# A change to a kernel

A Trainium2 kernel in Tile. Each change is traced through the code before it is run; then its result is given, and at the end why.

## The inputs

From the reference program:

~~~python
D_MODEL = 1024
BATCH = 1
SEQ = 512
DEPTH = 2
N_MEM = 256
GROUP_WIDTH = 512
D_MIX = 4 * GROUP_WIDTH
NORM_EPS = 1e-6
RET_HEADS = 4
RET_HEAD_DIM = 128
RET_CHUNK = 128
ROPE_BASE = 10000.0
SSD_HEADS = 8
SSD_HEAD_DIM = 64
SSD_GROUPS = 2
SSD_STATE = 128
SSD_CONV = 4
SSD_CHUNK = 128
SSD_BC = SSD_GROUPS * SSD_STATE
SSD_CONV_DIM = GROUP_WIDTH + 2 * SSD_BC
SSD_NORM_GROUP = GROUP_WIDTH // SSD_GROUPS
DT_MIN = 1e-3
DT_MAX = 1e-1
A_INIT_MIN = 1.0
A_INIT_MAX = 16.0
SB_HEADS = 4
SB_HEAD_DIM = 128
SB_BLOCK = 128
MEM_HEADS = 4
MEM_HEAD_DIM = 128
IN_SIZES = (GROUP_WIDTH, GROUP_WIDTH, GROUP_WIDTH, GROUP_WIDTH,
            SSD_CONV_DIM, GROUP_WIDTH, SSD_HEADS,
            GROUP_WIDTH, GROUP_WIDTH, GROUP_WIDTH, GROUP_WIDTH,
            GROUP_WIDTH, GROUP_WIDTH)
D_IN = sum(IN_SIZES)
kernel_name = 'hymba_style_ret_ssd_stickbreak_mem'
_drawn_inputs = setup_inputs
def setup_inputs(seed: int = 0) -> dict:
    key = jax.random.key(seed)
    ks = jax.random.split(key, 14)
    f32 = jnp.float32
    def gain(k, shape):
        return 1.0 + 0.02 * jax.random.normal(k, shape, f32)
    dt0 = jnp.exp(jax.random.uniform(ks[7], (DEPTH, SSD_HEADS), f32, math.log(DT_MIN), math.log(DT_MAX)))
    return {
        'x': jax.random.normal(ks[0], (BATCH, SEQ, D_MODEL), f32),
        'mem': jax.random.normal(ks[1], (BATCH, N_MEM, D_MODEL), f32),
        'pre_norm_g': gain(ks[2], (DEPTH, D_MODEL)),
        'post_norm_g': gain(ks[3], (DEPTH, D_MODEL)),
        'w_in': jax.random.normal(ks[4], (DEPTH, D_MODEL, D_IN), f32) * D_MODEL ** -0.5,
        'conv_w': jax.random.normal(ks[5], (DEPTH, SSD_CONV, SSD_CONV_DIM), f32) * SSD_CONV ** -0.5,
        'conv_b': 0.02 * jax.random.normal(ks[6], (DEPTH, SSD_CONV_DIM), f32),
        'dt_bias': dt0 + jnp.log(-jnp.expm1(-dt0)),
        'a_log': jnp.log(jax.random.uniform(ks[8], (DEPTH, SSD_HEADS), f32, A_INIT_MIN, A_INIT_MAX)),
        'd_skip': gain(ks[9], (DEPTH, SSD_HEADS)),
        'ssd_norm_g': gain(ks[10], (DEPTH, GROUP_WIDTH)),
        'mem_norm_g': gain(ks[11], (DEPTH, D_MODEL)),
        'w_mem_kv': jax.random.normal(ks[12], (DEPTH, D_MODEL, 2 * GROUP_WIDTH), f32) * D_MODEL ** -0.5,
        'w_out': jax.random.normal(ks[13], (DEPTH, D_MIX, D_MODEL), f32) * D_MIX ** -0.5,
    }
def setup_inputs(seed=0):
    import zlib
    import numpy as np
    out = dict(_drawn_inputs(seed))
    spreads = {}
    factors = {'post_norm_g': 2.747, 'd_skip': 5.026, 'ssd_norm_g': 3.499, 'mem_norm_g': 8.0}
    for name, (base, spread) in spreads.items():
        noise = np.random.default_rng([zlib.crc32(name.encode()), seed]).standard_normal(out[name].shape)
        drawn = base * np.exp(spread * noise) if base else spread * noise
        out[name] = jnp.asarray(drawn.astype(out[name].dtype))
    for name, factor in factors.items():
        out[name] = (out[name] * factor).astype(out[name].dtype)
    return out
~~~

## The kernel

This version passes the check below. Parts that the changes do not touch are left out, as marked.

~~~python
import math
import numpy as np
import concourse.bass as bass
import concourse.tile as tile
from concourse import mybir
F32 = mybir.dt.float32
F32R = mybir.dt.float32r
BF16 = mybir.dt.bfloat16
AF = mybir.ActivationFunctionType
ALU = mybir.AluOpType
AX = mybir.AxisListType
DEPTH = 2
P = 128
SEQ = 512
NT = SEQ // P
D = 1024
KC = D // P
D_IN = 6664
N_MEM = 256
HEADS = 4
HD = 128
GW = 512
EPS = 1e-6
SCALE = HD ** -0.5
NEG = -1e30
SSD_H = 8
RET_Q, RET_K, RET_V, RET_G = 0, 512, 1024, 1536
XBC, ZG, DTC = 2048, 3072, 3584
SB_Q, SB_K, SB_V, SB_G = 3592, 4104, 4616, 5128
MEM_Q, MEM_G = 5640, 6152
RET_ROW, SSD_ROW, SB_ROW, MEM_ROW = 0, 512, 1024, 1536
OUT_ROWS = [MEM_ROW + P * i for i in range(4)] + [SB_ROW + P * i for i in range(4)] \
    + [RET_ROW + P * i for i in range(4)] + [SSD_ROW + P * i for i in range(4)]
OUT_KEYS = [("mem", i) for i in range(4)] + [("sb", i) for i in range(4)] \
    + [("ret", i) for i in range(4)] + [("ssd", i) for i in range(4)]
def layer_blocks():
    def pairs(cols):
        return [("b", "w_in", cols[i:i + 2]) for i in range(0, len(cols), 2)]
# ... lines 39 to 56 left out
BLOCKS = layer_blocks()
NBLK = len(BLOCKS)
SUBW = 1024
SUBD = 4 * (256 + SSD_H)
def block_width(b):
    return 2 * (SUBD if BLOCKS[b % NBLK][0] == "d" else SUBW)
def pack_weights(w_in, w_mem_kv, w_out):
    src = {"w_in": w_in, "w_mem_kv": w_mem_kv, "w_out": w_out}
# ... lines 65 to 84 left out
NPAR = 8 * 4 + 8 + 32 + 32 + 4 + 4 + 8
PO = dict(convw=0, convb=32, dtb=40, alog=72, dskip=104, ssdg=108, memg=112)
def pack_params(conv_w, conv_b, dt_bias, a_log, d_skip, ssd_norm_g, mem_norm_g):
    out = np.empty((P, DEPTH, NPAR), np.float32)
    for l in range(DEPTH):
        o = out[:, l]
        o[:, 0:32] = conv_w[l].reshape(4, 8, P).transpose(2, 1, 0).reshape(P, 32)
        o[:, 32:40] = conv_b[l].reshape(8, P).T
        o[:, 40:72] = np.repeat(dt_bias[l], 4)[None]
        o[:, 72:104] = np.repeat(a_log[l], 4)[None]
        o[:, 104:108] = np.repeat(d_skip[l], 64).reshape(4, P).T
        o[:, 108:112] = ssd_norm_g[l].reshape(4, P).T
        o[:, 112:120] = mem_norm_g[l].reshape(8, P).T
    return out
def features_first(t):
    return np.ascontiguousarray(t.T.reshape(KC, P, -1).transpose(1, 0, 2).reshape(P, -1))
CO = dict(ident=0, tri=128, ones=256, neg=384, cos=512, sin=1024, ginv=1536, reps=1552)
NCON = 1552 + 64
RP, RJ = 32, 16
# ... lines 104 to 121 left out
class Pair:
    def __init__(self, K, cols=512, tag="s"):
        h, l = K.new(cols, F32R, tag), K.new(cols, F32R, tag)
        self.h, self.l, self.hf = h[:], l[:], h[:].bitcast(F32)
def v3(ap, a):
    return ap.rearrange("p (a b) -> p a b", a=a)
class Builder:
    SLOTS = {"s": 33, "y": 16, "r": 9}
    SMALL = 48
    SKEW = 2
    def __init__(self, tc, pools, args, taps=None):
        self.tc, self.nc = tc, tc.nc
        self.a = args
        self.taps = taps or {}
        self.fix, self.slots, self.small, self.wp, self.ps, self.dr = pools
        self.n = self.unit = 0
        self.todo, self.tanhs = [], []
        self.C = self.fixed(NCON + DEPTH * NPAR, F32, "consts")
# ... lines 140 to 145 left out
    def warm_up(self):
        self.nc.gpsimd.memset(self.b16[:], 0.0)
        b = self.mx()
        for _ in range(42):
            self.mm(b[:, 0:2 * P], self.b16[:, 0:P], self.b16[:], True, True)
    def name(self, s):
        self.n += 1
        return f"{s}{self.n}"
    def fixed(self, cols, dt, tag):
        return self.fix.tile([P, cols], dt, tag=tag, name=tag)
    def new(self, cols=512, dt=F32, tag="s"):
        assert cols <= 512
        return self.slots.tile([P, cols], dt, tag=tag, name=self.name(tag), bufs=self.SLOTS[tag])
    def buf(self, cols=512, tag="s"):
        return self.new(cols, F32, tag)[:]
    def defer(self, units, f, *a):
        self.todo.append((self.unit + units, len(self.todo), f, a))
    def tick(self, n=1):
        for _ in range(n):
            self.unit += 1
            while True:
                due = [x for x in self.todo if x[0] <= self.unit]
                if not due:
                    break
                x = min(due, key=lambda x: x[0])
                self.todo.remove(x)
                x[2](*x[3])
    def tiny(self, cols):
        assert cols <= 32
        return self.small.tile([P, cols], F32, tag="t", name=self.name("t"))[:]
    def pj(self):
        return self.ps.tile([P, 512], F32, tag="pj", name=self.name("pj"))[:]
    def mx(self):
        return self.ps.tile([P, 512], F32, tag="mx", name=self.name("mx"))[:]
    def con(self, name, n, parts=P):
        return self.C[:parts, CO[name]:CO[name] + n]
    def par(self, l, name, i, n=1):
        o = NCON + l * NPAR + PO[name] + i
        return self.C[:, o:o + n]
    def tap(self, name, ap):
        if name in self.taps:
            self.nc.sync.dma_start(self.taps[name], ap)
    NOSYNC = mybir.DependencyInfo(mybir.DependencyClass.NoSync, mybir.DependencyReason.DATA)
    def exp_ln_phase(self):
        self.ld = self.nc.scalar.preload_act_table_set("natural_log_exp_and_others").ins
        for i in self.tanhs:
            self.tc.add_manual_dep(self.ld, i.name, self.NOSYNC)
        self.tanhs = []
    def act1(self, out, in_, func, **k):
        i = self.nc.scalar.activation(out, in_, func, **k)
        self.tc.add_manual_dep(i.ins, self.ld.name, self.NOSYNC)
        return i
    def tanh(self, out, in_, **k):
        self.tanhs.append(self.nc.scalar.activation(out, in_, AF.Tanh, **k).ins)
    def packed(self, widths, cls):
        tiles, out = [], []
        for w in widths:
            t = next((t for t in tiles if t[1] + w <= 512), None)
            if t is None:
                t = [cls(), 0]
                tiles.append(t)
            out.append((t[0], slice(t[1], t[1] + w)))
            t[1] += w
        return out
    def pairs_packed(self, widths):
        return [(p.h[:, c], p.l[:, c], p.hf[:, c]) for p, c in self.packed(widths, lambda: Pair(self))]
    def mm(self, out, lhsT, rhs, start, stop):
        return self.nc.tensor.matmul(out, lhsT, rhs, start=start, stop=stop)
    def mm3(self, out, ah, al, bh, bl, start, stop):
        self.mm(out, ah, bh, start, False)
        self.mm(out, ah, bl, False, False)
        self.last_mm = self.mm(out, al, bh, False, stop)
    def split(self, src, h, l, hf):
        i = self.nc.scalar.copy(h, src)
        self.nc.vector.tensor_sub(l, src, hf)
        return i
    def pair(self, src, tag="s"):
        p = Pair(self, 512, tag)
        self.split(src, p.h, p.l, p.hf)
        return p
    NSUB = 5
    NRAW = 2
    def w_init(self):
        self.raw, self.sub = {}, {}
        self.nsubs = 2 * DEPTH * NBLK
        self.w_dma = self.w_off = self.w_split = self.w_cur = 0
        self.starting = True
    def w_prefetch(self, upto=None):
        if self.starting and upto is None:
            return
        while self.w_split < (upto or min(self.nsubs, self.w_cur + self.NSUB)):
            k = self.w_split
            self.w_load(k // 2)
            n = block_width(k // 2) // 2
            h, l = (self.wp.tile([P, SUBD], F32R, tag=t, name=self.name(t), bufs=self.NSUB)[:, :n] for t in ("wh", "wl"))
            src = self.raw[k // 2][:, (k % 2) * n:(k % 2 + 1) * n]
            for c in ((slice(0, n),) if k else (slice(0, n // 2), slice(n // 2, n))):
                self.w_last = self.split(src[:, c], h[:, c], l[:, c], h[:, c].bitcast(F32))
            self.sub[k] = (h, l)
            self.w_split += 1
            if k % 2:
                del self.raw[k // 2]
                self.w_load(k // 2 + self.NRAW)
    def w_load(self, b):
        while self.w_dma <= min(b, DEPTH * NBLK - 1):
            n = block_width(self.w_dma)
            r = self.wp.tile([P, 2 * SUBD], F32, tag="raw", name=self.name("raw"), bufs=self.NRAW)
            src = self.a["wts"][self.w_off:self.w_off + P * n].rearrange("(p n) -> p n", p=P)
            parts = (4, 2)[self.w_dma] if self.w_dma < 2 else 1
            for i in range(parts):
                c = slice(i * n // parts, (i + 1) * n // parts)
                self.nc.scalar.dma_start(r[:, c], src[:, c])
                if parts == 4 and i == 1:
                    self.mem_load(self.nc.scalar, (2, 3))
            self.raw[self.w_dma] = r
            self.w_dma += 1
            self.w_off += P * n
    def w_take(self, a):
        h, l = self.sub.pop(self.w_cur)
        self.w_cur += 1
        return v3(h, a), v3(l, a)
    def proj_b(self, x=None, n=SEQ):
        self.tick()
        xh, xl = x or self.hk
        wh, wl = self.w_take(KC)
        out = self.pj()[:, :n]
        if self.starting:
            for kc in range(KC):
                self.mm(out, wh[:, kc], xh(kc), kc == 0, False)
                self.mm(out, wh[:, kc], xl(kc), False, False)
            for kc in range(KC):
                self.last_mm = self.mm(out, wl[:, kc], xh(kc), False, kc == KC - 1)
            return out
        for kc in range(KC):
            self.mm3(out, wh[:, kc], wl[:, kc], xh(kc), xl(kc), kc == 0, kc == KC - 1)
        self.w_prefetch()
        return out
    def proj_a(self, x=None, nt=NT, extra=0):
        self.tick(2)
        xh, xl = x or self.hk
        n = 256 + extra
        per = 1 if extra else 2
        banks = [self.mx() if t > 1 or self.starting else self.pj() for t in range(nt // per)]
        for s in range(2):
            wh, wl = self.w_take(4)
            for t in range(nt):
                out = banks[t // per][:, n * (t % per):n * (t % per) + n]
                ts = slice(P * t, P * t + P)
                for j in range(4):
                    kc = 4 * s + j
                    self.mm3(out, xh(kc)[:, ts], xl(kc)[:, ts], wh[:, j], wl[:, j],
                             kc == 0 and t % per == 0, kc == KC - 1 and t % per == per - 1)
            self.w_prefetch()
        return banks
    def with_eps(self, s):
        self.nc.gpsimd.tensor_scalar(out=s, in0=s, scalar1=EPS, scalar2=None, op0=ALU.add)
    def rstd(self, a, b):
        r = self.tiny(1)
        self.nc.gpsimd.tensor_tensor(out=r, in0=a, in1=b, op=ALU.add)
        self.nc.gpsimd.tensor_tensor(out=r, in0=r, in1=self.mhalf[:, 0:1], op=ALU.pow)
        return r
    def normed(self, x, gB):
        nc = self.nc
        ss = self.tiny(2)
        hn = [self.buf(), self.buf()]
        for i in range(2):
            nc.scalar.activation(hn[i], x[i], AF.Square, scale=1.0 / 32.0, accum_out=ss[:, i:i + 1])
            if i == 0:
                self.with_eps(ss[:, 0:1])
        r = self.rstd(ss[:, 0:1], ss[:, 1:2])
        for i in range(2):
            nc.vector.scalar_tensor_tensor(out=hn[i], in0=x[i], scalar=r, in1=gB[i], op0=ALU.mult, op1=ALU.mult)
        return hn
    def transposed(self, hn, out):
        first = None
        for i in range(2):
            b = self.mx()
            for j in range(4):
                x = self.nc.tensor.transpose(b[:, P * j:P * j + P], hn[i][:, P * j:P * j + P], self.con("ident", P))
                first = first or x
            out(4 * i, b)
        return first
    def prenorm(self, x, gB, t):
        return self.turned(self.normed(x, gB), t)
    def turned(self, hn, t):
        ts = slice(P * t, P * t + P)
        H, HF, L = v3(self.hTh[:], KC), v3(self.hTh[:].bitcast(F32), KC), v3(self.hTl[:], KC)
        def out(k, b):
            ks = slice(k, k + 4)
            self.split(v3(b, 4), H[:, ks, ts], L[:, ks, ts], HF[:, ks, ts])
        return self.transposed(hn, out)
    def mem_load(self, queue, chunks):
        for i in chunks:
            self.mraw[i] = self.buf()
            queue.dma_start(self.mraw[i], self.a["memT"][:, 512 * i:512 * i + 512])
    def mem_tiles(self):
        ps = self.mp = [Pair(self) for _ in range(4)]
        def xk(which):
            return lambda kc: v3(getattr(ps[kc // 2], which), 2)[:, kc % 2]
        self.mx_ = (xk("h"), xk("l"))
        self.kT, self.mv = [], []
    def mem_pairs(self, l, i):
        nc, ps = self.nc, self.mp
        for kc in (2 * i, 2 * i + 1):
            p, s, g = ps[kc // 2], slice(256 * (kc % 2), 256 * (kc % 2) + 256), self.par(l, "memg", kc)
            m = self.mraw[kc // 2][:, s]
            nc.scalar.activation(p.h[:, s], m, AF.Copy, scale=g)
            nc.vector.scalar_tensor_tensor(out=p.l[:, s], in0=m, scalar=g, in1=p.hf[:, s], op0=ALU.mult, op1=ALU.subtract)
    def squares(self, raws, acc=None):
        nc = self.nc
        for x in raws:
            q = self.buf()
            nc.scalar.activation(q, x, AF.Square, scale=1.0 / 32.0)
            if acc is None:
                acc = q
            else:
                nc.gpsimd.tensor_tensor(out=acc, in0=acc, in1=q, op=ALU.add)
        return acc
    def col_rstd(self, sq, r):
        b = self.mx()
        for t in range(2):
            for i in range(2):
                self.mm(b[:, t:t + 1], sq[:, 256 * i + P * t:256 * i + P * t + P], self.con("ones", 1), i == 0, i == 1)
        self.nc.vector.tensor_scalar(out=r, in0=b[:, :2], scalar1=EPS, scalar2=None, op0=ALU.add)
        self.nc.gpsimd.tensor_tensor(out=r, in0=r, in1=self.mhalf[:, :2], op=ALU.pow)
    def to_rows(self, r, n):
        d = self.buf(P * n)
        for t in range(n):
            self.nc.vector.tensor_scalar(out=d[:, P * t:P * t + P], in0=self.con("ident", P), scalar1=r[:, t:t + 1],
                                         scalar2=None, op0=ALU.mult)
        b = self.mx()[:, :P * n]
        self.mm(b, self.con("ones", P), d, True, True)
        return b
    def mem_k(self, h):
        if h % 2 == 0:
            self.kT.append(Pair(self, 512, "y"))
        return self.proj_b(self.mx_, N_MEM)
    def behind(self, i):
        self.tc.add_manual_dep(i.ins, self.last_mm.ins.name, self.NOSYNC)
    def mem_k2(self, h, b):
        k, s = self.kT[h // 2], slice(N_MEM * (h % 2), N_MEM * (h % 2) + N_MEM)
        t = self.buf(N_MEM)
        self.nc.vector.tensor_tensor(out=t, in0=b, in1=self.mrow[:], op=ALU.mult)
        self.split(t, k.h[:, s], k.l[:, s], k.hf[:, s])
    def mem_v(self, mid=None):
        self.mem_v2(self.proj_a(self.mx_, 2)[0])
    def mem_v2(self, b):
        nc, p = self.nc, Pair(self, 512, "y")
        for t in range(2):
            s, r = slice(256 * t, 256 * t + 256), self.mcol[:, t:t + 1]
            nc.scalar.activation(p.h[:, s], b[:, s], AF.Copy, scale=r)
            nc.vector.scalar_tensor_tensor(out=p.l[:, s], in0=b[:, s], scalar=r, in1=p.hf[:, s], op0=ALU.mult, op1=ALU.subtract)
        self.mv.append(p)
    def scaled_pair(self, b, scale):
        q = Pair(self)
        self.nc.scalar.activation(q.h, b, AF.Copy, scale=scale)
        self.nc.vector.scalar_tensor_tensor(out=q.l, in0=b, scalar=scale, in1=q.hf, op0=ALU.mult, op1=ALU.subtract)
        return q
    @staticmethod
    def vcols(v, t, h):
        o = 256 * (t % 2) + HD * (h % 2)
        p = v[t // 2][h // 2]
        return p.h[:, o:o + HD], p.l[:, o:o + HD]
    def mem_head(self, h):
        nc = self.nc
        q = self.pair(self.proj_b())
        k, ks = self.kT[h // 2], slice(N_MEM * (h % 2), N_MEM * (h % 2) + N_MEM)
        w = [self.buf(), self.buf()]
        st = self.tiny(12)
        mx, sm, rc = st[:, 0:4], st[:, 4:8], st[:, 8:12]
        for i in range(2):
            b = self.mx()
            for t in (2 * i, 2 * i + 1):
                ts = slice(P * t, P * t + P)
                self.mm3(b[:, 256 * (t % 2):256 * (t % 2) + 256], q.h[:, ts], q.l[:, ts], k.h[:, ks], k.l[:, ks], True, True)
            m2 = mx[:, 2 * i:2 * i + 2]
            nc.vector.tensor_reduce(out=m2, in_=v3(b, 2), op=ALU.max, axis=AX.X)
            nc.vector.tensor_scalar(out=m2, in0=m2, scalar1=-SCALE, scalar2=None, op0=ALU.mult)
            for t in (2 * i, 2 * i + 1):
                s = slice(256 * (t % 2), 256 * (t % 2) + 256)
                self.act1(w[i][:, s], b[:, s], AF.Exp, bias=mx[:, t:t + 1], scale=SCALE, accum_out=sm[:, t:t + 1])
            nc.vector.reciprocal(rc[:, 2 * i:2 * i + 2], sm[:, 2 * i:2 * i + 2])
            for t in (2 * i, 2 * i + 1):
                s = w[i][:, 256 * (t % 2):256 * (t % 2) + 256]
                nc.vector.tensor_scalar(out=s, in0=s, scalar1=rc[:, t:t + 1], scalar2=None, op0=ALU.mult)
        o = self.buf(tag="y")
        self.defer(2, self.mem_head2, h, w, o)
        return o
    def mem_head2(self, h, w, y):
        nc = self.nc
        pT = []
        for m in range(2):
            b = self.mx()
            for t in range(NT):
                o = 256 * (t % 2) + P * m
                nc.tensor.transpose(b[:, P * t:P * t + P], w[t // 2][:, o:o + P], self.con("ident", P))
            pT.append(self.pair(b))
        self.defer(2, self.mem_head3, h, pT, y)
    def mem_head3(self, h, pT, y):
        b = self.mx()
        for m in range(2):
            o = 256 * m + HD * (h % 2)
            v = self.mv[h // 2]
            self.mm3(b, v.h[:, o:o + HD], v.l[:, o:o + HD], pT[m].h, pT[m].l, m == 0, m == 1)
        self.nc.scalar.copy(y, b)
    def sb_v(self, l):
        nc = self.nc
        banks = self.proj_a(extra=SSD_H)
        first = [Pair(self), Pair(self)]
        u = self.tiny(32)
        uv = u.rearrange("p (h c) -> p c h", c=4)
        bias = self.par(l, "dtb", 0, 32).rearrange("p (h c) -> p c h", c=4)
        for t, b in enumerate(banks):
            p, c = first[t // 2], slice(256 * (t % 2), 256 * (t % 2) + 256)
            self.split(b[:, :256], p.h[:, c], p.l[:, c], p.hf[:, c])
            nc.vector.tensor_add(uv[:, t], b[:, 256:256 + SSD_H], bias[:, t])
        self.defer(1, self.dt_chain, l, u)
        second = [self.pair(b) for b in self.proj_a()]
        return [[first[i], second[i]] for i in range(2)]
    def sb_head(self, h, v):
        nc = self.nc
        q = self.scaled_pair(self.proj_b(), SCALE)
        k = self.pair(self.proj_b())
        w = [t[:, c] for t, c in self.packed([P * (t + 1) for t in range(NT)], self.buf)]
        for t in range(NT):
            n = P * (t + 1)
            ts = slice(P * t, P * t + P)
            b = self.mx()[:, :n]
            self.mm(b, q.h[:, ts], k.h[:, :n], True, False)
            self.mm(b, q.h[:, ts], k.l[:, :n], False, False)
            self.mm(b, q.l[:, ts], k.h[:, :n], False, False)
            self.mm(b[:, P * t:n], self.b16[:, 0:P], self.b16[:, P:2 * P], False, True)
            u = w[t]
            nc.scalar.activation(u, b, AF.Abs)
            self.act1(u, u, AF.Exp, scale=-1.0)
            self.act1(u, u, AF.Ln, bias=1.0)
            nc.vector.scalar_tensor_tensor(out=u, in0=b, scalar=0.0, in1=u, op0=ALU.max, op1=ALU.add)
            nc.vector.tensor_tensor_scan(out=u[:, ::-1], data0=u[:, ::-1], data1=u[:, ::-1], initial=0.0,
                                         op0=ALU.add, op1=ALU.bypass)
            nc.vector.tensor_sub(u, b, u)
            self.act1(u, u, AF.Exp)
# ... lines 487 to 489 left out
    def sb_head2(self, h, v, w, y):
        nc = self.nc
        wT = self.pairs_packed([SEQ - P * j for j in range(NT)])
        for j in range(NT):
            b = self.mx()
            for t in range(j, NT):
                nc.tensor.transpose(b[:, P * t:P * t + P], w[t][:, P * j:P * j + P], self.con("ident", P))
            self.split(b[:, P * j:], *wT[j])
        self.defer(1, self.sb_head3, h, v, wT, y)
    def sb_head3(self, h, v, wT, y):
        b = self.mx()
        for j in range(NT):
            c = slice(P * j, SEQ)
            self.mm3(b[:, c], *self.vcols(v, j, h), wT[j][0], wT[j][1], j == 0, j == NT - 1)
        self.nc.scalar.copy(y, b)
# ... lines 505 to 521 left out
    def rope(self, b):
        nc = self.nc
        cos, sin = self.con("cos", SEQ), self.con("sin", SEQ)
        A, B = self.buf(), self.buf()
        nc.vector.tensor_tensor(out=B[0:64], in0=b[64:128], in1=sin[64:128], op=ALU.mult)
        nc.vector.tensor_tensor(out=B[64:128], in0=b[0:64], in1=sin[0:64], op=ALU.mult)
        nc.vector.tensor_tensor(out=A, in0=b, in1=cos, op=ALU.mult)
        nc.vector.tensor_add(A, A, B)
        return self.pair(A)
    def row_rstd(self, row, eps):
# ... lines 532 to 538 left out
        d = self.dr.tile([1, SEQ], F32, tag="row", name=self.name("row"), bufs=4)[:]
# ... lines 540 to 565 left out
        sq = [self.buf(tag="r")[0:64] for _ in range(2)]
# ... lines 567 to 573 left out
    def ret_head3(self, h, z, y):
        nc = self.nc
        vb = self.mx()[0:1]
        self.mm(vb, self.onesr[:, 0:1], z[:], True, True)
        self.defer(5, self.scaled, y, self.row_rstd(vb, self.con("reps", HEADS * RJ, RP)[:, RJ * h:RJ * h + RJ]))
    def scaled(self, y, rB):
        self.nc.vector.tensor_mul(y, y, rB)
# ... lines 581 to 584 left out
        self.act1(e, e, AF.Exp, scale=-1.0)
# ... lines 586 to 596 left out
    def dt_sums(self, l, da, delta):
# ... lines 598 to 604 left out
        rows = self.buf(256)[0:32]
# ... lines 606 to 611 left out
        d = self.dr.tile([2, 32, P], F32, tag="acs", name=self.name("acs"), bufs=2)
        for i in range(2):
            nc.sync.dma_start(d[i], rows[:, P * i:P * i + P])
        hp = self.small.tile([P, 40], F32, tag="hp", name=self.name("hp"), bufs=2)[:]
# ... lines 616 to 618 left out
    def conv(self, b, j):
        nc, hp = self.nc, self.ssd["hp"]
        acc, th = self.buf(), self.buf()
        def tap(i):
            return hp[:, 4 * j + i:4 * j + i + 1]
        nc.scalar.activation(acc, b, AF.Identity, bias=hp[:, 32 + j:33 + j], scale=tap(3))
        for s in (1, 2, 3):
            nc.vector.scalar_tensor_tensor(out=acc[:, s:], in0=b[:, :SEQ - s], scalar=tap(3 - s), in1=acc[:, s:],
                                           op0=ALU.mult, op1=ALU.add)
        self.tanh(th, acc)
        nc.vector.scalar_tensor_tensor(out=th, in0=th, scalar=1.0, in1=acc, op0=ALU.add, op1=ALU.mult)
        return th
    def gate(self, b):
        nc = self.nc
        th = self.buf()
        self.tanh(th, b, scale=0.5)
        nc.vector.scalar_tensor_tensor(out=th, in0=th, scalar=1.0, in1=b, op0=ALU.add, op1=ALU.mult)
        return th
    def per_head(self, name, g, c):
        s = self.ssd[name][:, 16 * g:16 * g + 16].rearrange("p (h c) -> p c h", c=4)[:, c]
        return s.unsqueeze(2).to_broadcast([P, 4, 64])
    def ssd_group(self, l, g, ysb):
        X = {"l": l, "g": g}
# ... lines 642 to 699 left out
    def ssd_states(self, X):
        nc, g, bt, xds = self.nc, X["g"], X["bt"], X["xds"]
        prev = X["prev"] = [self.buf(256) for _ in range(NT - 1)]
        for c in range(NT - 1):
            b = self.mx()[:, :256]
            self.mm(b, bt[:, P * c:P * c + P], xds[c // 2][:, 256 * (c % 2):256 * (c % 2) + 256], True, True)
            if c == 0:
                nc.vector.tensor_copy(prev[0], b)
            else:
                nc.vector.tensor_tensor(out=v3(prev[c], 4), in0=v3(prev[c - 1], 4), in1=self.per_head("etot", g, c), op=ALU.mult)
                nc.vector.tensor_add(prev[c], prev[c], b)
    def ssd_out(self, X, i):
        nc, g, S, y = self.nc, X["g"], self.ssd, X["y"][i]
        E = self.buf()
# ... lines 714 to 731 left out
    def ssd_var(self, X):
        nc = self.nc
        sq = [self.buf(tag="r") for _ in range(2)]
        for i in range(2):
            nc.scalar.activation(sq[i], X["y"][i], AF.Square, scale=1.0 / 16.0)
        nc.vector.tensor_add(sq[0], sq[0], sq[1])
        p = self.pair(sq[0], "r")
        row = self.mx()[0:1]
        self.mm(row, self.onesr[:, 0:1], p.h, True, False)
        self.mm(row, self.onesr[:, 0:1], p.l, False, True)
        X["rB"] = self.row_rstd(row, self.eps4[:RP])
    def ssd_norm(self, X):
        for i in range(2):
            y, k = X["y"][i], 2 * X["g"] + i
            self.nc.vector.scalar_tensor_tensor(out=y, in0=y, scalar=self.par(X["l"], "ssdg", k), in1=X["rB"],
                                                op0=ALU.mult, op1=ALU.mult)
            self.yT["ssd", k] = y
    def gated(self, key, y):
        G2 = self.gate(self.proj_b())
        self.nc.vector.scalar_tensor_tensor(out=y, in0=y, scalar=0.5, in1=G2, op0=ALU.mult, op1=ALU.mult)
        self.yT[key] = y
    def bcast_row(self, ap):
        g = [self.buf(), self.buf()]
        for i in range(2):
            self.nc.sync.dma_start(g[i], ap[:, 512 * i:512 * i + 512].to_broadcast([P, 512]))
        return g
    def out_unit(self, out, y, kc, t, w):
        wh, wl = w
        ts = slice(P * t, P * t + P)
        self.mm3(out, y.h[:, ts], y.l[:, ts], wh[:, kc % 2], wl[:, kc % 2], kc == 0, kc == 15)
    def y_pair(self, kc):
        return self.pair(self.yT[OUT_KEYS[kc]])
    def out_proj(self, l):
        nc = self.nc
        last = l == DEPTH - 1
        y_pair, ys, ys2 = self.y_pair, self.ys, {}
        self.turn = []
        banks = [self.pj() for _ in range(NT)]
        for kc in range(16):
            if 1 <= kc < 15:
# ... lines 772 to 776 left out
                w = self.w_take(2)
            for t in range(NT):
                self.out_unit(banks[t], ys[kc], kc, t, w)
            if kc % 2:
                self.w_prefetch()
            if kc == 6 and not last:
                self.mem_load(nc.sync, range(4))
            if kc == 8 and not last:
                self.mem_tiles()
                for i in range(4):
                    self.mem_pairs(l + 1, i)
        postB = self.bcast_row(self.a["post_norm_g"][l:l + 1])
        preB = None if last else self.bcast_row(self.a["pre_norm_g"][l + 1:l + 2])
        y0 = [self.buf() for _ in range(NT)]
        ss = [self.tiny(2) for _ in range(NT)]
        for t in range(NT):
            nc.vector.tensor_tensor(out=y0[t], in0=banks[t], in1=postB[0], op=ALU.mult)
            nc.scalar.activation(banks[t], banks[t], AF.Square, scale=1.0 / 32.0, accum_out=ss[t][:, 0:1])
            self.with_eps(ss[t][:, 0:1])
        banks = [self.mx() for _ in range(NT)]
        ys, subs, x1 = ys2, {}, []
        for step in range(16 + self.SKEW * (NT - 1)):
            if step == 8:
                xs = [self.load_x(t) for t in range(NT)]
            if 2 <= step + 1 < 16:
                ys[step + 1] = y_pair(step + 1)
            for t in range(NT):
                kc = step - self.SKEW * t
                if not 0 <= kc < 16:
                    continue
                if kc // 2 not in subs:
                    subs[kc // 2] = self.w_take(2)
                self.out_unit(banks[t], ys[kc], kc, t, subs[kc // 2])
                if t == NT - 1 and kc % 2:
                    self.w_prefetch()
                if kc == 15:
                    x1.append(self.post(l, t, xs[t], y0[t], banks[t], ss[t], postB[1], preB))
        self.yT = {}
        self.xsrc = x1
        if not last:
            for h in range(HEADS):
                self.mem_k2(h, self.mem_k(h))
                if h % 2:
                    self.behind(self.turn[h // 2])
            for i in range(2):
                self.mem_v()
                self.behind(self.turn[2 + i])
    def load_x(self, t):
        x = [self.buf(), self.buf()]
        for i in range(2):
            self.nc.sync.dma_start(x[i], self.xsrc[t][:, 512 * i:512 * i + 512])
        return x
    def post(self, l, t, x, y0, bank, ss, g1, preB):
        nc = self.nc
        y1, junk = self.buf(), self.buf()
        nc.scalar.activation(junk, bank, AF.Square, scale=1.0 / 32.0, accum_out=ss[:, 1:2])
        r = self.rstd(ss[:, 0:1], ss[:, 1:2])
        nc.vector.tensor_tensor(out=y1, in0=bank, in1=g1, op=ALU.mult)
        for i, y in enumerate((y0, y1)):
            nc.vector.scalar_tensor_tensor(out=x[i], in0=y, scalar=r, in1=x[i], op0=ALU.mult, op1=ALU.add)
        if preB:
            d = self.dr.tile([P, D], F32, tag="x1", name=self.name("x1"), bufs=NT)[:]
            self.turn.append(self.prenorm(x, preB, t))
        else:
            d = self.a["out"][P * t:P * t + P]
        for i in range(2):
            nc.sync.dma_start(d[:, 512 * i:512 * i + 512], x[i])
        return d
    def build(self):
        nc = self.nc
        self.hTh, self.hTl = self.fixed(KC * SEQ, F32R, "hTh"), self.fixed(KC * SEQ, F32R, "hTl")
        self.hk = (lambda kc: self.hTh[:, SEQ * kc:SEQ * kc + SEQ], lambda kc: self.hTl[:, SEQ * kc:SEQ * kc + SEQ])
        self.xsrc = [self.a["x"][P * t:P * t + P] for t in range(NT)]
        self.mrow, self.mcol = self.fixed(N_MEM, F32, "mrow"), self.fixed(2, F32, "mcol")
        self.mraw = {}
        self.w_init()
        with self.tc.manual_schedule():
            self.start()
        self.starting = False
        self.w_prefetch()
        self.yT = {}
        for l in range(DEPTH):
            self.layer(l)
        assert self.w_cur == self.nsubs and not self.todo
    def start(self):
        nc = self.nc
        self.warm_up()
        nc.sync.dma_start(self.C[:, NCON:NCON + DEPTH * NPAR], self.a["params"])
        self.mem_load(nc.sync, (0, 1))
        self.w_load(1)
        nc.sync.dma_start(self.C[:, 0:4 * P], self.a["consts"][:, 0:4 * P])
        self.mem_tiles()
        self.mem_pairs(0, 0)
        self.w_prefetch(1)
        for i in range(1, 4):
            self.mem_pairs(0, i)
        k = [self.mem_k(0)]
        self.w_prefetch(2)
        xs, hn = [], []
        gate = self.w_last
        for t in range(NT):
            x = [self.buf(), self.buf()]
            for i in range(2):
                d = nc.sync.dma_start(x[i], self.xsrc[t][:, 512 * i:512 * i + 512])
                if gate:
                    self.tc.add_manual_dep(d.ins, gate.ins.name, mybir.DependencyInfo(
                        mybir.DependencyClass.Sync, mybir.DependencyReason.DATA))
                    gate = None
            xs.append(x)
            if t == 0:
                preB = self.bcast_row(self.a["pre_norm_g"][0:1])
        nc.sync.dma_start(self.C[:, 4 * P:NCON], self.a["consts"][:, 4 * P:NCON])
        k.append(self.mem_k(1))
        self.w_prefetch(3)
        q = self.squares([self.mraw[i] for i in range(4)])
        self.w_prefetch(4)
        hn.append(self.normed(xs[0], preB))
        k.append(self.mem_k(2))
        self.w_prefetch(5)
        hn.append(self.normed(xs[1], preB))
        k.append(self.mem_k(3))
        self.turned(hn[0], 0)
        self.col_rstd(q, self.mcol[:])
        self.w_prefetch(6)
        hn.append(self.normed(xs[2], preB))
        v = [self.proj_a(self.mx_, 2)[0]]
        self.turned(hn[1], 1)
        rows = self.to_rows(self.mcol, 2)
        nc.scalar.copy(self.mrow[:], rows)
        self.w_prefetch(7)
        hn.append(self.normed(xs[3], preB))
        self.mem_k2(0, k[0])
        self.w_prefetch(8)
        self.mem_k2(1, k[1])
        v.append(self.proj_a(self.mx_, 2)[0])
        self.turned(hn[2], 2)
        self.mem_v2(v[0])
        self.turned(hn[3], 3)
        self.mem_v2(v[1])
        for h in range(2, HEADS):
            self.mem_k2(h, k[h])
        nc.vector.tensor_copy(self.b16[:, 0:P], self.con("ident", P))
        nc.vector.tensor_copy(self.b16[:, P:2 * P], self.con("neg", P))
        nc.vector.tensor_copy(self.onesr[:], self.con("ones", P))
    def layer(self, l):
        self.exp_ln_phase()
        while len(self.mv) < 2:
            self.mem_v()
        v = self.sb_v(l)
        ym = [self.mem_head(h) for h in range(HEADS)]
        ysb = [self.sb_head(h, v) for h in range(HEADS)]
        v = self.ret_v()
        yr = []
        for h in range(HEADS):
            yr.append(self.ret_head(h, v))
            self.gated(("mem", h), ym[h])
        for g in range(2):
            self.ssd_group(l, g, ysb)
        for h in range(HEADS):
            if h == HEADS - 1:
                self.ys = {kc: self.y_pair(kc) for kc in range(2)}
            self.gated(("ret", h), yr[h])
        self.out_proj(l)
def trunk(tc, args, taps=None):
    with tc.tile_pool(name="fix", bufs=1) as fix, \
            tc.tile_pool(name="slots", bufs=2) as slots, \
            tc.tile_pool(name="small", bufs=Builder.SMALL) as small, \
            tc.tile_pool(name="wp", bufs=2) as wp, \
            tc.tile_pool(name="ps", bufs=4, space=bass.MemoryType.PSUM) as ps, \
            tc.tile_pool(name="dr", bufs=4, space=bass.MemoryType.DRAM) as dr:
        b = Builder(tc, (fix, slots, small, wp, ps, dr), args, taps)
        b.build()
        return b
def lay_out(x, mem, pre_norm_g, post_norm_g, w_in, conv_w, conv_b, dt_bias, a_log, d_skip, ssd_norm_g, mem_norm_g,
            w_mem_kv, w_out):
    return {
        "x": x.reshape(SEQ, D),
        "memT": features_first(mem.reshape(N_MEM, D)),
        "pre_norm_g": pre_norm_g,
        "post_norm_g": post_norm_g,
        "wts": pack_weights(w_in, w_mem_kv, w_out),
        "params": pack_params(conv_w, conv_b, dt_bias, a_log, d_skip, ssd_norm_g, mem_norm_g).reshape(P, DEPTH * NPAR),
        "consts": shape_constants(),
    }
def kernel(**inputs):
    import concourse.bacc as bacc
    from concourse.bass_utils import run_bass_kernel_spmd
    arrays = lay_out(**{k: np.asarray(v) for k, v in inputs.items()})
    nc = bacc.Bacc("TRN2", target_bir_lowering=False, num_devices=1, dynamic_dma_scratch_size=1024)
    args = {n: nc.dram_tensor(n, a.shape, mybir.dt.from_np(a.dtype), kind="ExternalInput").ap() for n, a in arrays.items()}
    args["out"] = nc.dram_tensor("out", (SEQ, D), F32, kind="ExternalOutput").ap()
    with tile.TileContext(nc, schedule_with_timeline_sim=True) as tc:
        trunk(tc, args)
    r = run_bass_kernel_spmd(nc, [arrays], core_ids=[0])
    return r.results[0]["out"].reshape(1, SEQ, D)
~~~

## The check

Each version is built for the chip and then run in the instruction-level simulator with its race detector on. The run must end, and the outputs must be finite and agree with the reference within bounds. A version can fail by a data race, a semaphore race, a deadlock, NaN or inf, wrong values, a read of memory that it has not written, or a refusal by the build. The simulator fills memory that was never written with NaN and refuses most reads of bytes that still belong to an earlier tile. Tile gives a tile its slot at its first write; tiles of one tag take their slots in the order in which the code first writes them, while other ready work may be reordered; a deadlock over slots is found when the kernel is built. The race detector takes semaphore waits and drains, with what follows from them, as order. Queue order serves between TensorE's matmuls and transposes, except in the row-tile case below; on another engine it does not order a compute instruction's write after an earlier compute instruction's read, whatever the distance. It also counts as data races, when nothing orders them, two engines on one PSUM bank and 32-partition quadrant, reads included; two matmuls from different row tiles of one tiling mode into one bank and quadrant; and two Pool instructions in which different Q7 cores both read or both write the same 16 partitions, the cores being counted from each operand's start partition. A wait on an engine's compute instruction covers its earlier compute instructions. Most reads of SBUF or PSUM bytes last written under another tensor's name are refused, padding included.

## Change 1, to the kernel above

~~~diff
--- before.py
+++ after.py
@@ -216,9 +216,8 @@
         self.mm(out, ah, bl, False, False)
         self.last_mm = self.mm(out, al, bh, False, stop)
     def split(self, src, h, l, hf):
-        i = self.nc.scalar.copy(h, src)
+        self.nc.scalar.copy(h, src)
         self.nc.vector.tensor_sub(l, src, hf)
-        return i
     def pair(self, src, tag="s"):
         p = Pair(self, 512, tag)
         self.split(src, p.h, p.l, p.hf)
@@ -240,23 +239,27 @@
             h, l = (self.wp.tile([P, SUBD], F32R, tag=t, name=self.name(t), bufs=self.NSUB)[:, :n] for t in ("wh", "wl"))
             src = self.raw[k // 2][:, (k % 2) * n:(k % 2 + 1) * n]
             for c in ((slice(0, n),) if k else (slice(0, n // 2), slice(n // 2, n))):
-                self.w_last = self.split(src[:, c], h[:, c], l[:, c], h[:, c].bitcast(F32))
+                self.split(src[:, c], h[:, c], l[:, c], h[:, c].bitcast(F32))
+                if not k and not c.start:
+                    self.mem_pairs(0, 0)
             self.sub[k] = (h, l)
             self.w_split += 1
             if k % 2:
                 del self.raw[k // 2]
-                self.w_load(k // 2 + self.NRAW)
+                if not self.starting:
+                    self.w_load(k // 2 + self.NRAW)
     def w_load(self, b):
         while self.w_dma <= min(b, DEPTH * NBLK - 1):
             n = block_width(self.w_dma)
             r = self.wp.tile([P, 2 * SUBD], F32, tag="raw", name=self.name("raw"), bufs=self.NRAW)
             src = self.a["wts"][self.w_off:self.w_off + P * n].rearrange("(p n) -> p n", p=P)
-            parts = (4, 2)[self.w_dma] if self.w_dma < 2 else 1
-            for i in range(parts):
-                c = slice(i * n // parts, (i + 1) * n // parts)
-                self.nc.scalar.dma_start(r[:, c], src[:, c])
-                if parts == 4 and i == 1:
-                    self.mem_load(self.nc.scalar, (2, 3))
+            if self.starting:
+                for c in ((slice(0, n),) if self.w_dma else (slice(0, n // 2), slice(n // 2, n))):
+                    self.nc.sync.dma_start(r[:, c], src[:, c])
+                    if not self.w_dma and not c.start:
+                        self.mem_start()
+            else:
+                self.nc.scalar.dma_start(r[:, :n], src)
             self.raw[self.w_dma] = r
             self.w_dma += 1
             self.w_off += P * n
@@ -264,11 +267,11 @@
         h, l = self.sub.pop(self.w_cur)
         self.w_cur += 1
         return v3(h, a), v3(l, a)
-    def proj_b(self, x=None, n=SEQ):
+    def proj_b(self, x=None, n=SEQ, out=None):
         self.tick()
         xh, xl = x or self.hk
         wh, wl = self.w_take(KC)
-        out = self.pj()[:, :n]
+        out = self.pj()[:, :n] if out is None else out
         if self.starting:
             for kc in range(KC):
                 self.mm(out, wh[:, kc], xh(kc), kc == 0, False)
@@ -280,14 +283,17 @@
             self.mm3(out, wh[:, kc], wl[:, kc], xh(kc), xl(kc), kc == 0, kc == KC - 1)
         self.w_prefetch()
         return out
-    def proj_a(self, x=None, nt=NT, extra=0):
+    def proj_a(self, x=None, nt=NT, extra=0, between=(), turns=False):
         self.tick(2)
         xh, xl = x or self.hk
         n = 256 + extra
         per = 1 if extra else 2
-        banks = [self.mx() if t > 1 or self.starting else self.pj() for t in range(nt // per)]
+        banks = [self.mx() if t > 1 or turns else self.pj() for t in range(nt // per)]
+        self.marks = []
         for s in range(2):
             wh, wl = self.w_take(4)
+            for f in between if s else ():
+                f()
             for t in range(nt):
                 out = banks[t // per][:, n * (t % per):n * (t % per) + n]
                 ts = slice(P * t, P * t + P)
@@ -295,6 +301,7 @@
                     kc = 4 * s + j
                     self.mm3(out, xh(kc)[:, ts], xl(kc)[:, ts], wh[:, j], wl[:, j],
                              kc == 0 and t % per == 0, kc == KC - 1 and t % per == per - 1)
+                self.marks.append(self.last_mm)
             self.w_prefetch()
         return banks
     def with_eps(self, s):
@@ -334,10 +341,15 @@
             ks = slice(k, k + 4)
             self.split(v3(b, 4), H[:, ks, ts], L[:, ks, ts], HF[:, ks, ts])
         return self.transposed(hn, out)
-    def mem_load(self, queue, chunks):
-        for i in chunks:
+    def mem_load(self):
+        for i in range(4):
             self.mraw[i] = self.buf()
-            queue.dma_start(self.mraw[i], self.a["memT"][:, 512 * i:512 * i + 512])
+            self.nc.sync.dma_start(self.mraw[i], self.a["memT"][:, 512 * i:512 * i + 512])
+    def mem_start(self):
+        for i in range(2):
+            m = self.wp.tile([P, SUBD], F32R, tag="wl", name=self.name("mem"), bufs=self.NSUB)[:, :2 * SEQ].bitcast(F32)
+            self.nc.sync.dma_start(m, self.a["memT"][:, 1024 * i:1024 * i + 1024])
+            self.mraw[2 * i], self.mraw[2 * i + 1] = m[:, :SEQ], m[:, SEQ:]
     def mem_tiles(self):
         ps = self.mp = [Pair(self) for _ in range(4)]
         def xk(which):
@@ -351,23 +363,22 @@
             m = self.mraw[kc // 2][:, s]
             nc.scalar.activation(p.h[:, s], m, AF.Copy, scale=g)
             nc.vector.scalar_tensor_tensor(out=p.l[:, s], in0=m, scalar=g, in1=p.hf[:, s], op0=ALU.mult, op1=ALU.subtract)
-    def squares(self, raws, acc=None):
-        nc = self.nc
-        for x in raws:
-            q = self.buf()
-            nc.scalar.activation(q, x, AF.Square, scale=1.0 / 32.0)
-            if acc is None:
-                acc = q
-            else:
-                nc.gpsimd.tensor_tensor(out=acc, in0=acc, in1=q, op=ALU.add)
-        return acc
-    def col_rstd(self, sq, r):
-        b = self.mx()
+    def mem_squares(self):
+        nc, q = self.nc, [self.buf() for _ in range(4)]
+        for i in range(4):
+            nc.gpsimd.tensor_tensor(out=q[i], in0=self.mraw[i], in1=self.mraw[i], op=ALU.mult)
+        self.mq = q
+    def mem_add(self, i):
+        self.nc.gpsimd.tensor_tensor(out=self.mq[0], in0=self.mq[0], in1=self.mq[i], op=ALU.add)
+    def mem_cols(self):
+        b, sq, r = self.mx(), self.mq[0], self.mcol[:]
         for t in range(2):
             for i in range(2):
                 self.mm(b[:, t:t + 1], sq[:, 256 * i + P * t:256 * i + P * t + P], self.con("ones", 1), i == 0, i == 1)
-        self.nc.vector.tensor_scalar(out=r, in0=b[:, :2], scalar1=EPS, scalar2=None, op0=ALU.add)
+        self.nc.vector.tensor_scalar(out=r, in0=b[:, :2], scalar1=1.0 / D, scalar2=EPS, op0=ALU.mult, op1=ALU.add)
         self.nc.gpsimd.tensor_tensor(out=r, in0=r, in1=self.mhalf[:, :2], op=ALU.pow)
+    def mem_row(self):
+        self.nc.scalar.copy(self.mrow[:], self.to_rows(self.mcol, 2))
     def to_rows(self, r, n):
         d = self.buf(P * n)
         for t in range(n):
@@ -376,18 +387,18 @@
         b = self.mx()[:, :P * n]
         self.mm(b, self.con("ones", P), d, True, True)
         return b
-    def mem_k(self, h):
-        if h % 2 == 0:
-            self.kT.append(Pair(self, 512, "y"))
-        return self.proj_b(self.mx_, N_MEM)
-    def behind(self, i):
-        self.tc.add_manual_dep(i.ins, self.last_mm.ins.name, self.NOSYNC)
-    def mem_k2(self, h, b):
-        k, s = self.kT[h // 2], slice(N_MEM * (h % 2), N_MEM * (h % 2) + N_MEM)
-        t = self.buf(N_MEM)
-        self.nc.vector.tensor_tensor(out=t, in0=b, in1=self.mrow[:], op=ALU.mult)
-        self.split(t, k.h[:, s], k.l[:, s], k.hf[:, s])
-    def mem_v(self, mid=None):
+    def mem_k(self, i):
+        b = self.pj()
+        for h in range(2):
+            self.proj_b(self.mx_, N_MEM, b[:, N_MEM * h:N_MEM * h + N_MEM])
+        return b
+    def behind(self, i, j):
+        self.tc.add_manual_dep(i.ins, j.ins.name, self.NOSYNC)
+    def mem_k2(self, b):
+        t = self.buf()
+        self.nc.vector.tensor_tensor(out=v3(t, 2), in0=v3(b, 2), in1=self.mrow[:].unsqueeze(1).to_broadcast([P, 2, N_MEM]), op=ALU.mult)
+        self.kT.append(self.pair(t, "y"))
+    def mem_v(self):
         self.mem_v2(self.proj_a(self.mx_, 2)[0])
     def mem_v2(self, b):
         nc, p = self.nc, Pair(self, 512, "y")
@@ -450,7 +461,9 @@
         self.nc.scalar.copy(y, b)
     def sb_v(self, l):
         nc = self.nc
-        banks = self.proj_a(extra=SSD_H)
+        banks = self.proj_a(extra=SSD_H, turns=l == 0)
+        if l:
+            self.behind(self.turn[3], self.marks[1])
         first = [Pair(self), Pair(self)]
         u = self.tiny(32)
         uv = u.rearrange("p (h c) -> p c h", c=4)
@@ -780,7 +793,7 @@
             if kc % 2:
                 self.w_prefetch()
             if kc == 6 and not last:
-                self.mem_load(nc.sync, range(4))
+                self.mem_load()
             if kc == 8 and not last:
                 self.mem_tiles()
                 for i in range(4):
@@ -814,13 +827,12 @@
         self.yT = {}
         self.xsrc = x1
         if not last:
-            for h in range(HEADS):
-                self.mem_k2(h, self.mem_k(h))
-                if h % 2:
-                    self.behind(self.turn[h // 2])
+            for i in range(2):
+                self.mem_k2(self.mem_k(i))
+                self.behind(self.turn[i], self.last_mm)
             for i in range(2):
                 self.mem_v()
-                self.behind(self.turn[2 + i])
+            self.behind(self.turn[2], self.marks[1])
     def load_x(self, t):
         x = [self.buf(), self.buf()]
         for i in range(2):
@@ -862,59 +874,53 @@
         nc = self.nc
         self.warm_up()
         nc.sync.dma_start(self.C[:, NCON:NCON + DEPTH * NPAR], self.a["params"])
-        self.mem_load(nc.sync, (0, 1))
+        self.w_load(0)
+        nc.sync.dma_start(self.C[:, 0:4 * P], self.a["consts"][:, 0:4 * P])
         self.w_load(1)
-        nc.sync.dma_start(self.C[:, 0:4 * P], self.a["consts"][:, 0:4 * P])
+        xs = [self.load_x(0)]
+        preB = self.bcast_row(self.a["pre_norm_g"][0:1])
+        xs.append(self.load_x(1))
         self.mem_tiles()
-        self.mem_pairs(0, 0)
         self.w_prefetch(1)
         for i in range(1, 4):
             self.mem_pairs(0, i)
-        k = [self.mem_k(0)]
+        k = [self.pj(), self.pj()]
+        def keys(h):
+            self.proj_b(self.mx_, N_MEM, k[h // 2][:, N_MEM * (h % 2):N_MEM * (h % 2) + N_MEM])
+        keys(0)
         self.w_prefetch(2)
-        xs, hn = [], []
-        gate = self.w_last
-        for t in range(NT):
-            x = [self.buf(), self.buf()]
-            for i in range(2):
-                d = nc.sync.dma_start(x[i], self.xsrc[t][:, 512 * i:512 * i + 512])
-                if gate:
-                    self.tc.add_manual_dep(d.ins, gate.ins.name, mybir.DependencyInfo(
-                        mybir.DependencyClass.Sync, mybir.DependencyReason.DATA))
-                    gate = None
-            xs.append(x)
-            if t == 0:
-                preB = self.bcast_row(self.a["pre_norm_g"][0:1])
+        self.w_load(2)
+        xs += [self.load_x(2), self.load_x(3)]
+        self.mem_squares()
+        self.mem_add(1)
+        keys(1)
+        self.w_prefetch(4)
+        self.w_load(3)
         nc.sync.dma_start(self.C[:, 4 * P:NCON], self.a["consts"][:, 4 * P:NCON])
-        k.append(self.mem_k(1))
-        self.w_prefetch(3)
-        q = self.squares([self.mraw[i] for i in range(4)])
-        self.w_prefetch(4)
-        hn.append(self.normed(xs[0], preB))
-        k.append(self.mem_k(2))
+        hn = [self.normed(xs[0], preB)]
+        keys(2)
+        self.mem_add(2)
+        hn.append(self.normed(xs[1], preB))
         self.w_prefetch(5)
-        hn.append(self.normed(xs[1], preB))
-        k.append(self.mem_k(3))
+        self.mem_add(3)
+        keys(3)
         self.turned(hn[0], 0)
-        self.col_rstd(q, self.mcol[:])
         self.w_prefetch(6)
+        self.w_load(4)
         hn.append(self.normed(xs[2], preB))
-        v = [self.proj_a(self.mx_, 2)[0]]
-        self.turned(hn[1], 1)
-        rows = self.to_rows(self.mcol, 2)
-        nc.scalar.copy(self.mrow[:], rows)
-        self.w_prefetch(7)
+        v = [self.proj_a(self.mx_, 2, between=[lambda: self.turned(hn[1], 1), lambda: self.w_prefetch(7), self.mem_cols])[0]]
         hn.append(self.normed(xs[3], preB))
-        self.mem_k2(0, k[0])
         self.w_prefetch(8)
-        self.mem_k2(1, k[1])
-        v.append(self.proj_a(self.mx_, 2)[0])
-        self.turned(hn[2], 2)
-        self.mem_v2(v[0])
+        v.append(self.proj_a(self.mx_, 2, between=[lambda: self.turned(hn[2], 2), self.mem_row])[0])
+        self.w_load(5)
+        self.w_prefetch(9)
         self.turned(hn[3], 3)
-        self.mem_v2(v[1])
-        for h in range(2, HEADS):
-            self.mem_k2(h, k[h])
+        for i in range(2):
+            self.mem_v2(v[i])
+        self.w_prefetch(10)
+        for i in range(2):
+            self.mem_k2(k[i])
+        self.w_load(6)
         nc.vector.tensor_copy(self.b16[:, 0:P], self.con("ident", P))
         nc.vector.tensor_copy(self.b16[:, P:2 * P], self.con("neg", P))
         nc.vector.tensor_copy(self.onesr[:], self.con("ones", P))
~~~

### Trace

1. Diff, in order.
 - `split` no longer returns its instruction; `w_last` goes.
 - `w_prefetch`: `mem_pairs(0, 0)` runs after the first half-split of sub 0; the follow-on `w_load` is skipped while starting.
 - `w_load`: the sync queue while starting, block 0 in two halves with `mem_start()` between; afterwards one scalar-queue DMA.
 - `proj_b` takes `out`; `proj_a` takes `between` and `turns`, and records `marks`.
 - `mem_start`: memT lands in two "wl" tiles viewed as F32.
 - `squares`/`col_rstd` become `mem_squares`, `mem_add`, `mem_cols`, `mem_row`.
 - `mem_k` puts two heads in one pj bank; `mem_k2` evacuates both.
 - `sb_v`: four mx banks in layer 0; in layer 1, `turn[3]` goes behind `marks[1]`.
 - `out_proj` and `start` are reordered.

2. Slots of "wl" (5). First writes in order: mem0, mem1, wl0, wl1, wl2, then wl3, wl4 and wl5, each into a slot that an earlier tile frees: mem0, mem1 and wl0 free enough for them. Does wl3 wait on a later reader? mem0 is read by `mem_pairs(0, 0..1)` and by `mem_squares()`, and `mem_squares()` stands before `w_prefetch(4)`, which creates subs 2 and 3. mem1 is likewise finished. wl5 is in `w_prefetch(6)`, after `keys(0)`; wl6 needs wl1 (`keys(1)`), wl7 wl2, wl8 wl3, all consumed earlier. wl9 needs wl4, used by the first value projection. "wh" holds subs 0..4; sub 5 takes sub 0's place, and so on. No forward wait.

3. Does keeping `self.mraw` alive hold those slots? A release depends on a tile's accessors. The old `start` kept mraw 4, mp 8, xs 8, preB 2, squares 4, hn 8 and the diagonal 1 referenced, 35 tiles on 33 "s" slots, and it passed; references do not hold slots.

4. "raw" (2 slots). w_load(0) and (1) fill both. `w_load(2)` follows `w_prefetch(2)`, which ends block 0's reads; `w_load(3)` follows `w_prefetch(4)`; `w_load(4)` follows `w_prefetch(6)`; `w_load(5)` follows `w_prefetch(8)`; `w_load(6)` follows `w_prefetch(10)`. After starting, `w_prefetch()` runs to 8+5=13: subs 10, 11, 12. Sub 11 calls `w_load(7)`, which takes raw5's slot after its last split; sub 12 reads block 6, loaded. The chain continues unbroken. Since these DMAs now share the sync queue, could one block a load that frees it? w_load(2) waits on sub 1's split, whose data was issued earlier; w_load(3) waits on sub 3's split, hence perhaps on Pool squares of mem0, also loaded earlier. Neither needs a later sync DMA.

5. Bytes and shapes. The first half of block 0 is 1024 columns, exactly sub 0. `SUBD` is 4*264=1056, so the `[:, :2 * SEQ]` view of 1024 columns fits. memT has 2048 columns; i=0,1 cover 0..1023 and 1024..2047. Source and destination are both F32, so the HWDGE copy is no cast. `mem_tiles()` precedes `w_prefetch(1)`, so `mp` exists when the nested `mem_pairs(0, 0)` runs; params were issued first. Reads use the same tile, so nothing is read under another name.

6. "s" slots in `start`: x0 2, preB 2, x1 2, pairs 8, x2/x3 4, squares 4, hn0 2, hn1 2: 26 with no release counted. hn2, hn3, the diagonal and two `t` bring 33 even without releases, and many have happened. No slot wait can close on itself.

7. Norm numbers. Pool squares SBUF F32 tiles, legal. The three adds precede `mem_cols`, which sits in the first value projection's `between`. `scalar1=1.0 / D, scalar2=EPS` with mult, add equals the old 1/32 scaling squared plus EPS. `mcol` is written before `mem_row` reads it and before `mem_v2`. `mrow` is written before `mem_k2`. The Pool chain is on like partitions, and Tile tracks its dependencies.

8. PSUM. Two heads share a bank: does head 1's start flag spoil head 0? The Trainium skill's PSUM page says `first_mm` clears bits, not data, over the bank; head 0's group is already complete and head 1 uses columns 256..511, so nothing is lost. pj in `start`: k0, k1, v0, v1, all four. v's bank stays open over `between`, but transposes and `mem_cols` go to mx. Layer 0's `sb_v` takes four mx; its second `proj_a` takes two pj, free once evacuated by the `mem_k2`/`mem_v2` code ahead of it. ACT and DVE reads of one bank in `split`, `mem_v2` and `pair` are ordered because the subtract reads `hf`.

9. `mem_k2`: in0 PSUM as [P,2,256], in1 SBUF broadcast to [P,2,256], out SBUF; one PSUM input, legal. `kT` gets index 0 then 1, as `kT[h // 2]` wants. Tag "y" has the same four-plus-four tiles.

10. Layer change. Are weights still taken in order? Four key subs, then four value subs, as before; ticks are unchanged too. `turn[0]` and `turn[1]` stay behind the same heads. `turn[2]` is behind the second `mem_v`'s `marks[1]`, last matmul of s=0, which reads `mp` only; its pj bank is the fourth.

11. `turn[3]` behind `sb_v`'s `marks[1]`: is there a cycle? That mark is s=0, t=1, in pj, since `turns` is false for l=1. Its operands are hT columns 128..255 of kc 0..3. `turned(..., 3)` writes columns 384..511 of each kc, disjoint. pj slots five and six need the two `mem_k2`, which wait on no turn; `t` needs two "s" slots, while hn3 holds two. The mx banks for t=2,3 are first written after turn 3's mx in code order, and PE reaches them after it. The sub's weights reuse slots freed by memory keys. So no cycle on actual bytes. A tracker that took the strided write as one range would see one; nothing printed shows that.

12. Removed waits: the Sync dependency of the x load on `w_last` only delayed the load; the x tiles are fresh. Left-out lines (772 to 776 among them) are not guessed at; all printed users of the changed helpers match the new signatures. `self.turn` exists when l=1.

13. Weighing: no certain fault. The riskiest access is `self.behind(self.turn[3], self.marks[1])`, closed by `ts = slice(P * t, P * t + P)`, which keeps token tiles 1 and 3 apart; next is memT in "wl", closed by `mem_squares()` standing before `w_prefetch(4)`. A pass is forecast, with the remaining risk a build-time deadlock.

Verdict before the run: it passes the check (chance of passing: 80 in 100).

### Result

The version passed the check. It also gave the right result on a Trainium2 chip.

## Why change 1 passed

A near version deadlocked:

~~~text
DeadlockException: Deadlock detected!
Tile raw914_5047 (needed by I-5048, InstDMACopy from kernel.py::262) is waiting for a slot of tag 'raw' of pool 'wp' (bufs=2); all of that tag's slots are held by raw895_4889, raw903_4954.
Tile wh912_5043 (needed by I-5045, InstTensorCopy from kernel.py::219) is waiting for a slot of tag 'wh' of pool 'wp' (bufs=5); all of that tag's slots are held by wh887_4850, wh893_4885, wh896_4915, wh901_4950, wh904_4980.
If the tiles on a line above must be live at the same time, raise bufs= for their tag or give some of them another tag.
  line 974, in kernel: with tile.TileContext(nc, schedule_with_timeline_sim=True) as tc:
~~~

From that version to this one:

~~~diff
--- before.py
+++ after.py
@@ -284,10 +284,10 @@
         self.w_prefetch()
         return out
-    def proj_a(self, x=None, nt=NT, extra=0, between=()):
+    def proj_a(self, x=None, nt=NT, extra=0, between=(), turns=False):
         self.tick(2)
         xh, xl = x or self.hk
         n = 256 + extra
         per = 1 if extra else 2
-        banks = [self.mx() if t > 1 or self.starting else self.pj() for t in range(nt // per)]
+        banks = [self.mx() if t > 1 or turns else self.pj() for t in range(nt // per)]
         self.marks = []
         for s in range(2):
@@ -462,7 +462,7 @@
     def sb_v(self, l):
         nc = self.nc
-        banks = self.proj_a(extra=SSD_H)
+        banks = self.proj_a(extra=SSD_H, turns=l == 0)
         if l:
-            self.behind(self.turn[3], self.marks[2])
+            self.behind(self.turn[3], self.marks[1])
         first = [Pair(self), Pair(self)]
         u = self.tiny(32)
~~~

The place most easily broken is layer 1's start, where `self.behind(self.turn[3], self.marks[1])` holds the first transpose of token tile 3 until a matmul of `sb_v` that stands later in the code. It holds because the marks run one per token tile in each pass of `s`, so `marks[1]` is s=0, t=1, and with `extra=SSD_H` each token tile has a bank of its own. By `self.mx() if t > 1 or turns else self.pj()`, with `turns` false for l=1, that matmul writes a "pj" bank. It therefore needs no "mx" tile and reads none of tile 3's columns.

The near version used `marks[2]`: t=2, an "mx" bank. `turned` takes its "mx" banks earlier in the code. The deciding rule is the check's own: tiles of one tag are first written in code order. So `marks[2]` had to follow turn 3's first "mx" write, while turn 3 had to follow `marks[2]`: a cycle.

The message names neither. It shows `raw914_5047` and `wh912_5043` waiting, with both "raw" and all five "wh" slots held. Likely this is the consequence: TensorE stops consuming weights, so no slot frees. The same run also had `self.starting` in the place of `turns`; that alters only the banks of the value projections in `start` and of layer 0's `sb_v`, and is no part of this cycle. The two edits were not run apart. The near version gave no program for a chip.

The trace in hindsight. Step 11 decided it: it puts `marks[1]` in "pj" and notes that the "mx" banks for t=2,3 are "first written after turn 3's mx in code order", the very relation that `marks[2]` violates.

False in step 10: "which reads `mp` only". That matmul also reads a weight tile, through `wh[:, j]`.

False in step 11: "of kc 0..3". The mark is the last matmul of the last `mm3` of the j loop, so kc 3 alone.

False in step 3: that the old `start` kept all 35 tiles referenced. `squares` returned only its first tile and `to_rows` let its diagonal go, so 31 stayed referenced, fewer than the 33 slots. The count in the old `start` therefore does not prove that references hold no slots; there it rests on the step's own statement that a release depends on a tile's accessors.

False in step 8 for `mem_v2`: the subtract's read of `hf` orders the two engines only within one half. The second half's activation and the first half's subtract read the same bank with no such link, and they are kept apart because Tile serializes two engines on one bank.

None of these alters the cycle argument. The sums recount correctly: 35 old tiles as listed, 26 and then 33 "s" tiles, and 8+5=13. Step 5's width for block 0 rests on `layer_blocks`, partly left out. The pass settles step 11's doubt about a tracker merging strided ranges, and the remaining risk of a build-time deadlock.

To carry over. When a manual dependency holds an earlier instruction behind a later one, check which pool tag each first writes: if the later one opens a tile of a tag whose earlier tile the held instruction opens, first-write order closes a cycle.
